# A change to a kernel

A Trainium2 kernel in raw Bass. Each change is traced through the code before it is run; then its result is given, and at the end why.

## The inputs

From the reference program:

~~~python
D_MODEL = 1024
BATCH = 1
SEQ = 1024
DEPTH = 1
N_ATT_HEADS = 8
ATT_HEAD_DIM = 128
KV_LORA = 256
IDX_HEADS = 8
IDX_DIM = 64
TOPK_MAX = 256
Q_BLOCK = 128
N_RET_HEADS = 4
RET_QK_DIM = 128
RET_V_DIM = 256
RET_CHUNK = 128
N_GROUPS = 4
EXPERTS_PER_GROUP = 4
N_EXPERTS = N_GROUPS * EXPERTS_PER_GROUP
EXPERT_FF = 256
TOP_K_EXPERTS = 2
EPS = 1e-6
ATT_Q_W = N_ATT_HEADS * ATT_HEAD_DIM
RET_QK_W = N_RET_HEADS * RET_QK_DIM
RET_V_W = N_RET_HEADS * RET_V_DIM
SPLITS = (ATT_Q_W, KV_LORA, IDX_HEADS * IDX_DIM, IDX_DIM, IDX_HEADS,
          RET_QK_W, RET_QK_W, RET_V_W, RET_V_W, D_MODEL, D_MODEL)
IN_WIDTH = sum(SPLITS)
kernel_name = "hybrid_dsa_retention_hmoe_block"
_drawn_inputs = setup_inputs
def setup_inputs(seed: int = 0) -> dict:
    key = jax.random.key(seed)
    ks = jax.random.split(key, 24)
    L = DEPTH
    f32 = jnp.float32
    def nrm(k, shape, fan_in):
        return jax.random.normal(k, shape, f32) * (fan_in ** -0.5)
    def gain(k, shape):
        return 1.0 + 0.02 * jax.random.normal(k, shape, f32)
    return {
        "x": jax.random.normal(ks[0], (BATCH, SEQ, D_MODEL), f32),
        "norm1_g": gain(ks[1], (L, D_MODEL)),
        "w_in": nrm(ks[2], (L, D_MODEL, IN_WIDTH), D_MODEL),
        "kv_norm_g": gain(ks[3], (L, KV_LORA)),
        "w_kv_up": nrm(ks[4], (L, KV_LORA, 2 * ATT_HEAD_DIM), KV_LORA),
        "q_norm_g": gain(ks[5], (L, ATT_HEAD_DIM)),
        "k_norm_g": gain(ks[6], (L, ATT_HEAD_DIM)),
        "idx_k_norm_g": gain(ks[7], (L, IDX_DIM)),
        "ret_norm_g": gain(ks[8], (L, N_RET_HEADS, RET_V_DIM)),
        "w_att_branch": nrm(ks[9], (L, ATT_Q_W, D_MODEL), ATT_Q_W),
        "w_ret_branch": nrm(ks[10], (L, RET_V_W, D_MODEL), RET_V_W),
        "w_out": nrm(ks[11], (L, D_MODEL, D_MODEL), D_MODEL),
        "norm2_g": gain(ks[12], (L, D_MODEL)),
        "w_group_router": nrm(ks[13], (L, D_MODEL, N_GROUPS), D_MODEL),
        "b_group_router": 0.01 * jax.random.normal(ks[14], (L, N_GROUPS), f32),
        "w_expert_router": nrm(ks[15], (L, D_MODEL, N_EXPERTS), D_MODEL),
        "b_expert_router": 0.01 * jax.random.normal(ks[16], (L, N_EXPERTS), f32),
        "w_exp_gate": nrm(ks[17], (L, N_EXPERTS, D_MODEL, EXPERT_FF), D_MODEL),
        "w_exp_up": nrm(ks[18], (L, N_EXPERTS, D_MODEL, EXPERT_FF), D_MODEL),
        "w_exp_down": nrm(ks[19], (L, N_EXPERTS, EXPERT_FF, D_MODEL), EXPERT_FF),
    }
def setup_inputs(seed=0):
    import zlib
    import numpy as np
    out = dict(_drawn_inputs(seed))
    spreads = {}
    factors = {'kv_norm_g': 4.135,
     'q_norm_g': 4.737,
     'k_norm_g': 7.95,
     'ret_norm_g': 21.436,
     'b_group_router': 15.638,
     'b_expert_router': 45.068,
     'norm2_g': 6.763}
    for name, (base, spread) in spreads.items():
        noise = np.random.default_rng([zlib.crc32(name.encode()), seed]).standard_normal(out[name].shape)
        drawn = base * np.exp(spread * noise) if base else spread * noise
        out[name] = __import__('jax').numpy.asarray(drawn.astype(out[name].dtype))
    for name, factor in factors.items():
        out[name] = (out[name] * factor).astype(out[name].dtype)
    return out
~~~

## The kernel

This version passes the check below. Parts that the changes do not touch are left out, as marked.

~~~python
from contextlib import ExitStack
import numpy as np
import concourse.bass as bass
from concourse import mybir
ALU = mybir.AluOpType
ACT = mybir.ActivationFunctionType
F32 = mybir.dt.float32
F32R = mybir.dt.float32r
I32 = mybir.dt.int32
U32 = mybir.dt.uint32
X = mybir.AxisListType.X
P = 128
S = 1024
D = 1024
NT = S // P
KT = D // P
HA, DH = 8, 128
# ... lines 18 to 20 left out
HR, DK, DV = 4, 128, 256
NG, EPG, NE, FF = 4, 4, 16, 256
# ... lines 23 to 25 left out
BANK = 512
# ... lines 27 to 82 left out
class Banks:
# ... lines 84 to 87 left out
        self.at = {}
    def use(self, name, bank, n=1):
        before = sorted({self.released[b] for b in range(bank, bank + n)} - {None})
        self.count[bank] += 1
        for b in range(bank, bank + n):
            self.released[b] = (bank, self.count[bank])
        self.at[name] = (bank, self.count[bank], before)
    def col(self, name):
        return self.at[name][0] * BANK
    def wait_free(self, eng, name):
        for b, n in self.at[name][2]:
            eng.wait_ge(self.free[b], n)
    def wait_full(self, eng, name):
        eng.wait_ge(self.full[self.at[name][0]], self.at[name][1])
    def wait_read(self, eng, name):
        eng.wait_ge(self.free[self.at[name][0]], self.at[name][1])
    def filled(self, inst, name):
        inst.then_inc(self.full[self.at[name][0]], 1)
    def read(self, inst, name):
        inst.then_inc(self.free[self.at[name][0]], 1)
# ... lines 108 to 120 left out
        self.n, self.half, self.parity = n, n // 2, n % 2
# ... lines 122 to 131 left out
def program(nc, w, scratch, out):
    ctx = ExitStack()
    with ctx:
        def sem(name):
            return ctx.enter_context(nc.semaphore(name))
# ... lines 137 to 148 left out
        small = sb("small", [P, 512])
# ... lines 150 to 157 left out
        n_hi = sb("n_hi", [P, KT, S], F32R)
        n_lo = sb("n_lo", [P, KT, S], F32R)
        NR, NH = 4, 4
# ... lines 161 to 163 left out
        w_hi = [sb(f"w_hi{i}", [P, BANK], F32R) for i in range(NH)]
        w_lo = [sb(f"w_lo{i}", [P, BANK], F32R) for i in range(NH)]
# ... lines 166 to 196 left out
        ro = r1t("ro", [P, NT, DV], 11008)
        gate = r1t("gate", [P, NT, 2 * DV], 13056)
        rT = r1t("rT", [P, S], 17408)
        rT_odd = [sb("rT_odd0", [P, BANK], at=up_at), r1t("rT_odd1", [P, BANK], 18432)]
# ... lines 201 to 214 left out
        c11_kept = r1t("c11_kept", [P, 4, BANK], 13312)
        prob = [r1t(f"prob{i}", [P, S], 4096 + i * S) for i in range(4)]
        pT = r1t("pT", [P, NT, 2, 4 * P], 8192)
# ... lines 218 to 266 left out
        q_dram, att_dram, ret_dram = scratch["q"], scratch["att"], scratch["ret"]
# ... lines 268 to 273 left out
        hi_ready, lo_ready, chunk_used = sem("hi_ready"), sem("lo_ready"), sem("chunk_used")
# ... lines 275 to 282 left out
        sT_done, state_done, ret_stored = sem("sT_done"), sem("state_done"), sem("ret_stored")
        o_mu, o_var, o_rstd, o_done = sem("o_mu"), sem("o_var"), sem("o_rstd"), sem("o_done")
# ... lines 285 to 307 left out
        def cols(src, c0, n, at=0):
# ... lines 309 to 359 left out
        ga, gb = number["ga"] * KT, number["gb"] * KT
        products = [("gb", 0), ("gb", 1)] + [(name, g) for name in REST for g in range(2)]
# ... lines 362 to 368 left out
        for c, (i, k) in enumerate(chunks):
# ... lines 370 to 372 left out
            elif k == KT - 1:
# ... lines 374 to 380 left out
        bk = Banks(full, free)
        def use_block(name):
            for b in range(8):
                bk.use((name, b), b)
        for k in range(KT):
            bk.use(("xT", 0, k), k)
        for b in range(4):
            bk.use(("kv", b), b)
        for k in range(KT):
            bk.use(("xT", 1, k), 4 + k % 4)
        for b in range(4, 8):
            bk.use(("kv", b), b)
        use_block("qi")
        for j in range(2):
            for half in range(2):
                bk.use(("cT", j, half), 2 * j + half)
        for half in range(2):
            bk.use(("kiT", half), 4 + half)
        for i in range(4):
            bk.use(("kvu", i), i)
        KT_TILE = 6
        for t in range(2, NT):
            if t == KT_TILE:
                for half in range(2):
                    bk.use(("kT", half), 6 + half)
            for h in range(HI):
                bk.use(("idx", t, h), 2 * ((h + (3 if t < KT_TILE else 0)) % 4), 2)
        def use_phase1(h):
            for half in range(2):
                bk.use(("krow", h, half), half)
            for half in range(2):
                bk.use(("sc", h, half), 2 + half)
            for i in range(4):
                bk.use(("kvs", h, i), 4 + i)
        def use_phase2(h):
            for i in range(4):
                bk.use(("ro", h, i), i)
# ... lines 418 to 424 stand in the diff
            if name == "ga":
                for g in range(2):
                    bk.use(("qT", 0, g), 2 + g)
            for f in range(4):
                bk.use((name, 4 + f), 4 + f)
# ... lines 430 to 436 stand in the diff
        STEPS = NT * HA
# ... lines 438 to 459 stand in the diff
        for t in range(NT):
            bk.use(("wo0", t), t)
        for t in range(4):
            bk.use(("wo1a", t), t)
        for t in range(NT):
            bk.use(("hT", t, 0), 4 + t % 4)
        for t in range(4, NT):
            bk.use(("wo1b", t), t)
        for t in range(4):
            bk.use(("hT", t, 1), t % 2)
        for g in range(2):
            bk.use(("rt", g), 2 + g)
        for t in range(4, NT):
            bk.use(("hT", t, 1), t % 2)
        bk.use(("lgt",), 4)
        bk.use(("rank",), 6)
        bk.use(("token",), 7)
        bk.use(("p_slot",), 6)
        B_XT, B_GU, B_AT, B_Y = 0, 2 * BANK, 3 * BANK, 4 * BANK
        def bank(name, n=BANK):
            c = bk.col(name)
            return ps[:, c:c + n]
        def used(c):
            if isinstance(used_at[c], int):
                return chunk_used, used_at[c]
# ... lines 485 to 492 left out
        block = ctx.enter_context(nc.Block())
        @block.sync
        def _(sp):
            def load_chunk(c):
                for slot_at, piece, _, before in raws[c]:
                    if before >= 0:
                        sp.wait_ge(lo_ready, before + 1)
# ... lines 500 to 507 left out
            for c in range(ga + 4):
# ... lines 509 to 513 left out
            def load_q(t):
                if t >= 2:
                    bk.wait_full(sp, ("qT", t - 2, 1))
# ... lines 517 to 519 left out
                bk.wait_full(sp, ("ro", HR - 2 + t, 3))
                rows = qrow[t][:].rearrange("p h d -> p (h d)")[:, 0:(1 + t) * BANK]
                sp.dma_start(rows, q_dram[t * P:(t + 1) * P, 0:(1 + t) * BANK]).then_inc(q_in[t], 16)
            sp.wait_ge(q0_stored, 16 * NT)
            load_q(0)
            for c in range(ga + 4, ga + KT):
# ... lines 526 to 528 left out
            for c in range(gb, gb + NR - 1):
                load_chunk(c)
            load_q(2)
            kept_rows = [n2_dram[i * 4 * P:(i + 1) * 4 * P, 0:BANK].rearrange("(f p) s -> p f s", p=P) for i in range(2)]
            for f in range(4):
                bk.wait_read(sp, ("ga", f))
            sp.dma_start(kept_rows[0], u1_kept[:]).then_inc(u1_out, 16)
# ... lines 536 to 541 stand in the diff
                if t == NT - 1:
                    bk.wait_read(sp, ("lg", HA * (NT - 1) - 1))
                    for c in range(gb + NR - 1, gb + NR + NH - 1):
                        load_chunk(c)
                for g in range(2):
                    bk.wait_read(sp, ("pv", t, g))
                sp.dma_start(att_dram.rearrange("(h p) s -> p h s", p=P)[:, :, t * P:(t + 1) * P],
# ... lines 549 to 551 left out
            load_chunk(gb + KT - 1)
# ... lines 553 to 556 left out
            for c in range(gb + KT, number["ba0"] * KT):
                load_chunk(c)
            sp.wait_ge(ret_stored, 48 * HR)
            for n, (name, k) in enumerate(act_chunks):
# ... lines 561 to 563 left out
                else:
                    sp.wait_ge(lo_ready, (number["m7"] + 1) * KT)
                src = att_dram if name[:2] == "ba" else ret_dram
# ... lines 567 to 578 left out
            def load_weights(b, j, e, **new):
                if j == 2:
                    rows = w["w_down"][bass.ds(e * FF, FF), :].rearrange("(p k) n -> p (k n)", p=P)
                    sp.dma_start(e_raw[b][2][:], rows, **new).then_inc(ew_in[b][2], 16)
                    return
                for at, src in ((0, w["w_gate"]), (FF, w["w_up"])):
                    rows = src[bass.ds(e * D, D), :].rearrange("(p k) f -> p (k f)", p=P)[:, j * 1024:(j + 1) * 1024]
                    sp.dma_start(e_raw[b][j][:, at * 4:at * 4 + 1024], rows, **new).then_inc(ew_in[b][j], 16)
# ... lines 587 to 626 left out
        @block.tensor
        def _(pe):
            mm, tr = nc.tensor.matmul, nc.tensor.transpose
            def three(out, a, b, first, last, skip=False):
                mm(out, a[0], b[0], start=first, stop=False, skip_group_check=skip)
                mm(out, a[0], b[1], start=False, stop=False, skip_group_check=skip)
                return mm(out, a[1], b[0], start=False, stop=last, skip_group_check=skip)
            def turn_q(t, g):
                pe.wait_ge(q_scaled, t + 1)
                bk.wait_free(pe, ("qT", t, g))
# ... lines 637 to 657 stand in the diff
                            bk.wait_free(pe, (name, b))
                        fs, ts = slice(f * P, (f + 1) * P), slice(q[1] * BANK, (q[1] + 1) * BANK)
                        at = 4 * q[0] + k % 4
                        last = three(bank((name, b)), (w_hi[c % NH][:, fs], w_lo[c % NH][:, fs]), (n_hi[:, at, ts], n_lo[:, at, ts]),
                                     starts and k % 4 == 0, k % 4 == 3, skip=True)
                        if k % 4 == 3:
                            bk.filled(last, (name, b))
                        elif f == 3:
                            last.then_inc(chunk_used, 1)
            def gemm(name):
# ... lines 668 to 673 left out
                for k in range(KT):
                    c = i * KT + k
                    pe.wait_ge(lo_ready, c + 1)
# ... lines 677 to 679 left out
                    wh, wl = w_hi[c % NH], w_lo[c % NH]
                    for b in range(8):
# ... lines 682 to 685 left out
                        if kind == "R":
                            t = slice(b * P, (b + 1) * P)
                            last = three(o[:, :width], (n_hi[:, k, t], n_lo[:, k, t]),
                                         (wh[:, :width], wl[:, :width]), f, l)
                        elif kind in ("C", "A") or b < 4:
                            fs = slice(b // 2 * P, (b // 2 + 1) * P)
                            ts = slice(b % 2 * BANK, (b % 2 + 1) * BANK)
                            act = (a_hi[n % 2][:, ts], a_lo[n % 2][:, ts]) if kind == "A" else (n_hi[:, k, ts], n_lo[:, k, ts])
                            last = three(o, (wh[:, fs], wl[:, fs]), act, f, l)
                        else:
                            for s in range(2):
                                t = slice((2 * (b - 4) + s) * P, (2 * (b - 4) + s + 1) * P)
                                last = three(o[:, s * DV:(s + 1) * DV], (n_hi[:, k, t], n_lo[:, k, t]),
                                             (wh[:, 2 * DK:], wl[:, 2 * DK:]), f and s == 0, l, skip=True)
                        if l:
                            bk.filled(last, (name, b))
                        elif b == 7:
                            last.then_inc(chunk_used, 1)
# ... lines 704 to 706 left out
            for t in range(4):
                pe.wait_ge(xn_done, t + 1)
                for k in range(KT):
                    last = turn_x(0, k, t)
                    if t == 3:
                        bk.filled(last, ("xT", 0, k))
            def turn_second(ks):
                pe.wait_ge(xn_done, NT)
                for k in ks:
# ... lines 716 to 718 left out
                    bk.filled(last, ("xT", 1, k))
            def kv_rows(k, tiles):
                c = number["kv"] * KT + k
                pe.wait_ge(lo_ready, c + 1)
                for b in tiles:
# ... lines 724 to 730 left out
                    elif b == 7:
                        last.then_inc(chunk_used, 1)
# ... lines 733 to 768 left out
            def turn_k():
                pe.wait_ge(k_n, NT)
                for half in range(2):
# ... lines 772 to 774 left out
                    bk.filled(last, ("kT", half))
# ... lines 776 to 778 left out
            for t in range(2, NT):
# ... lines 780 to 782 left out
                for h in range(HI):
# ... lines 784 to 786 left out
                    s = slice(h % 2 * DI, (h % 2 + 1) * DI)
                    for k0 in range(0, nk, BANK):
                        n = min(BANK, nk - k0)
                        qs, ks = slice(t * P, (t + 1) * P), slice(k0, k0 + n)
                        last = three(ps[:, c + k0:c + k0 + n], (qiT_hi[s, h // 2, qs], qiT_lo[h // 2][s, qs]),
                                     (kiT_hi[s, ks], kiT_lo[s, ks]), True, True)
                    bk.filled(last, name)
            def phase1(h):
                for half in range(2):
# ... lines 796 to 800 left out
                    for t in range(4):
                        cs = slice((4 * half + t) * P, (4 * half + t + 1) * P)
                        last = tr(bank(name)[:, t * P:(t + 1) * P], rkT[:, cs], ident)
                    bk.filled(last, name)
                for half in range(2):
                    name = ("sc", h, half)
                    bk.wait_free(pe, name)
                    for t in range(4):
                        cs = slice((4 * half + t) * P, (4 * half + t + 1) * P)
                        last = mm(bank(name)[:, t * P:(t + 1) * P], rkT[:, cs], rqT[h % 2][:, cs], start=True, stop=True)
                    bk.filled(last, name)
                for half in range(2):
                    pe.wait_ge(free[half], bk.at[("krow", h, half)][1])
                for i in range(4):
                    name = ("kvs", h, i)
                    bk.wait_free(pe, name)
                    for s in range(2):
                        c = 2 * i + s
                        if c < NT - 1:
                            last = mm(bank(name)[:, s * DV:(s + 1) * DV], krow[:, c, :], rv[h % 2][:, c, :], start=True, stop=True)
                    bk.filled(last, name)
            def phase2(h):
                pe.wait_ge(sT_done, h + 1)
                pe.wait_ge(state_done, h + 1)
                for i in range(4):
                    name = ("ro", h, i)
                    bk.wait_free(pe, name)
                    for s in range(2):
                        c = 2 * i + s
                        o = bank(name)[:, s * DV:(s + 1) * DV]
# ... lines 831 to 833 left out
                    bk.filled(last, name)
            def turn(h):
                pe.wait_ge(o_done, h + 1)
                for j in range(2):
                    for half in range(2):
                        name = ("rT", h, j, half)
                        bk.wait_free(pe, name)
                        for t in range(4):
                            last = tr(bank(name)[:, t * P:(t + 1) * P], ro[:, 4 * half + t, j * P:(j + 1) * P], ident)
# ... lines 843 to 849 stand in the diff
                    name = ("lg", m)
                    bk.wait_free(pe, name)
                    if h % 4 == 0:
                        bk.wait_read(pe, ("qT", t, h // 4))
                    c = bk.col(name)
                    for k0 in range(0, nk, BANK):
                        n = min(BANK, nk - k0)
                        last = three(ps[:, c + k0:c + k0 + n].rearrange("p (t k) -> p t k", k=P),
                                     (qT_hi[t % 2][:, h, :], (qT_lo[t % 2] if t else qT_lo_first)[h // 4][:, h % 4, :]),
                                     (kT_hi[:, k0:k0 + n].rearrange("p (t k) -> p t k", k=P), kT_lo[:, k0 // P:(k0 + n) // P]), True, True)
                    bk.filled(last, name)
                if LAG <= m < STEPS + LAG:
                    t, h = divmod(m - LAG, HA)
                    pe.wait_ge(p_done, m - LAG + 1)
                    for i in range(t // 4 + 1):
                        name = ("pT", m - LAG, i)
# ... lines 866 to 868 left out
                        bk.filled(last, name)
                if pv_at(m):
                    t, g, part = pv_at(m)
                    name = ("pv", t, g)
                    if part == 0:
                        bk.wait_free(pe, name)
                        for i in range(t // 4 + 1):
                            bk.wait_read(pe, ("pT", HA * t + 4 * g + 3, i))
                    for kt in range(part * (t + 1) // 4, (part + 1) * (t + 1) // 4):
                        last = mm(bank(name), kvu[:, kt, DH:2 * DH], pT[:, kt, g], start=kt == 0, stop=kt == t)
                    if part == 3:
                        bk.filled(last, name)
                if q_turned_at(m):
                    turn_q(*q_turned_at(m))
            for name in [b[0] for b in blocks[number["gb"]:number["wo0"]]]:
                gemm(name)
            def turn_h(t, c):
# ... lines 886 to 890 left out
                bk.filled(last, name)
            def logits(g, c):
# ... lines 893 to 900 left out
                if c == 1:
                    bk.filled(last, name)
# ... lines 903 to 910 left out
            def gemm_out(name, between):
                tiles = OUT_TILES[name]
                for k in range(KT):
                    n = number[name] * KT + k
                    pe.wait_ge(lo_ready, n + 1)
                    if name == "wo0":
                        pe.wait_ge(mix_lo, 2 * (k + 1))
                    for t in tiles:
# ... lines 919 to 924 left out
                        elif t == tiles[-1]:
                            last.then_inc(chunk_used, 1)
# ... lines 927 to 931 left out
            def last_rows():
                def step(t, k):
                    n = number["wo1b"] * KT + k
                    ts = slice(t * P, (t + 1) * P)
                    if t == 4:
                        pe.wait_ge(lo_ready, n + 1)
# ... lines 938 to 942 left out
                    elif t == NT - 1:
                        last.then_inc(chunk_used, 1)
# ... lines 945 to 1051 left out
        def _(act):
            seq = Seq(act, s_act)
            A = nc.scalar.activation
            def hi(c):
                if c >= len(chunks):
                    return
                width = width_of(c)
                if c in summed:
                    act.wait_ge(sums_done, summed.index(c) + 1)
                else:
                    act.wait_ge(w_in[raws[c][0][0]], landed[c])
                if c >= NH:
                    act.wait_ge(*used(c - NH))
                nc.scalar.copy(w_hi[c % NH][:, :width], split_from(c)[:, :width]).then_inc(hi_ready, 1)
# ... lines 1066 to 1151 left out
            def out_gate(p):
                if p:
                    act.wait_ge(o_done, 2 * p)
# ... lines 1155 to 1160 left out
            def out_head(h):
                if h == 2:
                    act.wait_ge(q0_stored, 16 * NT)
                for b in range(8):
# ... lines 1165 to 1168 left out
                    elif b < 4:
# ... lines 1170 to 1172 left out
                    bk.read(nc.scalar.copy(dst, bank(name)), name)
            def out_q(b):
                places = [qrow[t][:, 4:8].rearrange("p h d -> p (h d)") if b == 1 and t == 0 else (qst1 if b else qst0)[t][:]
                          for t in range(NT)]
                for t in range(NT):
                    name = (f"q{b}", t)
                    bk.wait_full(act, name)
                    bk.read(nc.scalar.copy(places[t], bank(name)), name)
# ... lines 1181 to 1183 left out
            def square_q0(t):
                for h in range(4):
                    col = S_QR + HA * t + h
# ... lines 1187 to 1193 left out
            def out_phase1(h):
                for half in range(2):
                    name = ("krow", h, half)
                    bk.wait_full(act, name)
                    bk.read(A(krow[:, 4 * half:4 * half + 4, :].rearrange("p t d -> p (t d)"), bank(name), ACT.Identity,
                              scale=cst[:, K_KD + h:K_KD + h + 1]), name)
                for half in range(2):
                    name = ("sc", h, half)
                    bk.wait_full(act, name)
                    bk.read(nc.scalar.copy(sT[:, 4 * half:4 * half + 4, :].rearrange("p t d -> p (t d)"), bank(name)), name)
                for i in range(4):
# ... lines 1205 to 1207 left out
                    bk.read(nc.scalar.copy(state[:, 2 * i:2 * i + m, :].rearrange("p t d -> p (t d)"), bank(name, m * DV)), name)
            def out_phase2(h):
                if h:
                    act.wait_ge(full[7], bk.at[("rT", h - 1, 1, 1)][1])
                for i in range(4):
                    name = ("ro", h, i)
                    bk.wait_full(act, name)
                    for s in range(2):
                        c = 2 * i + s
                        inst = A(ro[:, c, :], bank(name)[:, s * DV:(s + 1) * DV], ACT.Identity,
                                 scale=cst[:, K_QD + h:K_QD + h + 1], accum_out=small[:, 96 + c:97 + c])
                        bk.read(inst, name) if s else seq(inst)
            def out_stats(h):
                act.wait_ge(o_mu, h + 1)
                for c in range(NT):
                    inst = A(junk2[:], ro[:, c, :], ACT.Square, bias=small[:, 104 + c:105 + c], accum_out=small[:, 112 + c:113 + c])
                    seq(inst) if c < NT - 1 else inst.then_inc(o_var, 1)
                act.wait_ge(o_var, h + 1)
            def out_turn(h):
                for j in range(2):
                    dst = [r[:] for r in rT_odd] if j else [rT[:, 0:BANK], rT[:, BANK:]]
                    if h:
                        act.wait_ge(ret_stored, 48 * h)
                    for half in range(2):
                        name = ("rT", h, j, half)
                        bk.wait_full(act, name)
                        bk.read(A(dst[half], bank(name), ACT.Identity,
                                  scale=gains[:, GRT + 2 * h + j:GRT + 2 * h + j + 1]), name)
# ... lines 1236 to 1241 stand in the diff
                    else:
                        act.dma_start(rows, rT[:]).then_inc(ret_stored, 16)
            def out_block(name):
                for k in range(KT):
                    hi(number[name] * KT + k + NH - 1)
                    if name == "gate1":
                        square_q0(k)
                kind, i = name[:-1], int(name[-1])
                {"gate": out_gate, "head": out_head, "q": out_q}[kind](i)
                if name == "q1":
                    hi(ga + NH - 1)
            def out_qT(t, g):
                name = ("qT", t, g)
# ... lines 1255 to 1258 left out
                nc.scalar.copy(qT_hi[t % 2][:, 4 * g:4 * g + 4, :].rearrange("p h q -> p (h q)"), bank(name)).then_inc(qT_hi_done, 1)
            def out_first(name):
                hi(ga + NH)
                out_stats(3)
                for c in range(ga + NH + 1, ga + KT):
                    hi(c)
# ... lines 1265 to 1272 stand in the diff
                    out_stats(1)
# ... lines 1274 to 1279 stand in the diff
                    bk.wait_read(act, ("lg", m))
                    A(prob[h % 4][:, :nk], prob[h % 4][:, :nk], ACT.Exp, bias=small[:, 128 + h:129 + h],
                      scale=-1.0, accum_out=small[:, 144 + h:145 + h]).then_inc(ex_done, 1)
                if pv_at(m) and pv_at(m)[2] == 3:
# ... lines 1284 to 1289 stand in the diff
                        act.wait_ge(att_stored[t % 2], 16 * (t // 2))
                    bk.read(nc.scalar.copy(aT[t % 2][:, 4 * g:4 * g + 4, :].rearrange("p h q -> p (h q)"), bank(name)), name)
                if q_turned_at(m - 1):
                    out_qT(*q_turned_at(m - 1))
                if LAG - 1 <= m < STEPS + LAG - 1:
                    t, h = divmod(m - LAG + 1, HA)
                    g = h // 4
                    for i in range(t // 4 + 1):
                        name = ("pT", m - LAG + 1, i)
                        bk.wait_full(act, name)
                        n = min(4, t + 1 - 4 * i)
                        if m == LAG - 1:
# ... lines 1302 to 1304 left out
                        bk.read(nc.scalar.copy(pT[:, 4 * i:4 * i + n, g, h % 4 * P:(h % 4 + 1) * P],
# ... lines 1306 to 1316 left out
            def turned_sum(n, k):
                q, at = ((0, 1), (0, 0), (1, 0), (0, 1))[n], f_sum[(1, 0, 0, 1)[n]]
                act.wait_ge(t_built, 4 * (0, 0, 1, 2)[n] + k + 1)
                if n:
                    act.wait_ge(*used(gb + (3, 7, 15)[n - 1]))
                nc.scalar.copy(n_hi[:, 4 * q[0] + k, q[1] * BANK:(q[1] + 1) * BANK], at[:, k]).then_inc(t_hi, 1)
            def out_product(j):
                name, g = products[j]
                for f in range(4):
                    nb = (name, 4 * g + f)
                    if j == 0:
                        bk.wait_full(act, ("gb", f))
                        bk.read(nc.scalar.copy(sig[3][:, f, 0:BANK], bank(("gb", f))), ("gb", f))
                    if j == 1:
                        bk.wait_full(act, ("gb", 4 + f))
                        bk.read(A(sig[2][:, f, 0:BANK], bank(("gb", 4 + f)), ACT.Sigmoid), ("gb", 4 + f))
# ... lines 1333 to 1342 left out
            for c in range(6 * KT):
                if c >= 4 and c % 4 == 0:
                    out_product(c // 4 - 1)
                hi(gb + c + NH - 1)
                for n, first in enumerate((4, 8, 18, 25)):
                    if first <= c < first + 4:
                        turned_sum(n, c - first)
# ... lines 1350 to 1352 left out
            def mix_part(m):
                act.wait_ge(mixed, m + 1)
                f, hs = m // 2, slice(m % 2 * BANK, (m % 2 + 1) * BANK)
                nc.scalar.copy(n_hi[:, f, hs], sig[2 + f // 4][:, f % 4, hs]).then_inc(mix_hi, 1)
# ... lines 1357 to 1484 left out
        def _(dve):
# ... lines 1486 to 1522 left out
            for b in range(8):
                dve.wait_ge(qi_hi_done, b + 1)
                hs = slice(b % 2 * BANK, (b % 2 + 1) * BANK)
                bk.read(V.tensor_tensor(qiT_lo[b // 2][:, hs], bank(("qi", b)), qiT_hi[:, b // 2, hs].bitcast(F32), ALU.subtract), ("qi", b))
            for half in range(2):
                dve.wait_ge(ki_hi_done, half + 1)
                hs = slice(half * BANK, (half + 1) * BANK)
                bk.read(V.scalar_tensor_tensor(kiT_lo[:, hs], bank(("kiT", half)), gains[:, GKI:GKI + 1], kiT_hi[:, hs].bitcast(F32),
                                               ALU.mult, ALU.subtract), ("kiT", half))
            def lo_kT():
                for half in range(2):
                    name = ("kT", half)
                    dve.wait_ge(kT_hi_done, half + 1)
                    bk.read(V.scalar_tensor_tensor(kT_lo[:, 4 * half:4 * half + 4], bank(name).rearrange("p (t k) -> p t k", k=P), gains[:, GK:GK + 1],
# ... lines 1537 to 1558 left out
            def out_phase1(h):
                for half in range(2):
                    bk.wait_read(dve, ("sc", h, half))
                V.tensor_tensor(sT[:], sT[:], cst[:, K_RM + h * P:K_RM + (h + 1) * P].unsqueeze(1).to_broadcast([P, NT, P]),
                                ALU.mult).then_inc(sT_done, 1)
                for i in range(4):
                    bk.wait_read(dve, ("kvs", h, i))
                for c in range(1, NT - 1):
                    inst = V.scalar_tensor_tensor(state[:, c, :], state[:, c - 1, :], GC[h], state[:, c, :], ALU.mult, ALU.add)
                    if c == NT - 2:
# ... lines 1569 to 1580 stand in the diff
                    src = qrow[t][:, 4:8] if t == 0 else qst1[t][:].rearrange("p (h d) -> p h d", d=DH)
                    if t:
                        dve.wait_ge(q_squares, t)
                    seq(V.tensor_tensor(q_sq[:], src, src, ALU.mult))
                    V.tensor_reduce(small[:, S_QR + HA * t + 4:S_QR + HA * (t + 1)], q_sq[:], X, ALU.add).then_inc(q_squares, 1)
            def take_rounds(sc, first, end):
                for r in range(first, end):
# ... lines 1588 to 1590 left out
            for t in range(NT):
                nk = (t + 1) * P
                sc = dist[:, tile_off(t):tile_off(t) + nk]
                if nk <= TOPK:
# ... lines 1595 to 1597 left out
                    continue
# ... lines 1599 to 1603 left out
            def out_qT(t, g):
                if (t, g) == (0, 0):
                    dve.wait_ge(q1_stored, 16 * (NT - 1))
                if (t, g) == (1, 1):
                    dve.wait_ge(ret_stored, 48 * HR)
                dve.wait_ge(qT_hi_done, 2 * t + g + 1)
                name = ("qT", t, g)
                bk.read(V.tensor_tensor((qT_lo[t % 2] if t else qT_lo_first)[g][:].rearrange("p h q -> p (h q)"), bank(name),
                                        qT_hi[t % 2][:, 4 * g:4 * g + 4, :].rearrange("p h q -> p (h q)").bitcast(F32), ALU.subtract), name)
# ... lines 1613 to 1626 stand in the diff
                    name = ("lg", m)
                    bk.wait_full(dve, name)
                    c = bk.col(name)
                    if m >= 4:
                        for i in range((m - 4) // HA // 4 + 1):
                            bk.wait_full(dve, ("pT", m - 4, i))
                    bk.read(V.tensor_tensor_reduce(out=prob[h % 4][:, :nk], in0=ps[:, c:c + nk], in1=dist[:, tile_off(t):tile_off(t) + nk],
                                                   scale=-(2.0 ** -(h + 1)), scalar=3e38, op0=ALU.add, op1=ALU.min,
                                                   accum_out=small[:, 128 + h:129 + h]), name)
                if m >= 1:
                    t, h = divmod(m - 1, HA)
                    nk = (t + 1) * P
                    dve.wait_ge(ex_done, m)
# ... lines 1640 to 1645 stand in the diff
                if n >= len(act_chunks):
                    return
                dve.wait_ge(a_hi_ready, n + 1)
                V.tensor_tensor(a_lo[n % 2][:], a_raw[n % 2][:], a_hi[n % 2][:].bitcast(F32), ALU.subtract).then_inc(a_lo_ready, 1)
            def sub(out, a, b):
                return V.tensor_tensor(out, a, b, ALU.subtract)
# ... lines 1652 to 1673 left out
            def n_part(r, q, k):
                return [n[:, 4 * r + k, q * BANK:(q + 1) * BANK].bitcast(F32) for n in (n_hi, n_lo)]
# ... lines 1676 to 1692 left out
            def turned_lo_sum(n, k):
# ... lines 1694 to 1696 left out
                sub(n_lo[:, 4 * q[0] + k, q[1] * BANK:(q[1] + 1) * BANK], at[:, k], hi_part).then_inc(t_lo, 1)
                dve.wait_ge(t_lo, 4 * n + k + 1)
            def out_product(j):
                name, g = products[j]
                for f in range(4):
# ... lines 1702 to 1704 left out
                    if out is None:
                        continue
# ... lines 1707 to 1709 left out
                    elif name == "m6":
                        bk.wait_read(dve, ("gb", f))
# ... lines 1712 to 1874 left out
            for j, part in enumerate((p_hi, p_lo)):
                inst = V.tensor_tensor(tile_p[:, :, j, :], tile_hot, part[:].bitcast(F32).unsqueeze(2).to_broadcast([P, NS, 32]), ALU.mult)
# ... lines 1877 to 1931 left out
        def _(pool):
# ... lines 1933 to 1936 left out
            def rstd(dst, src, n, width, last=None):
                seq(G.tensor_scalar(dst, src, 1.0 / width, EPS, ALU.mult, ALU.add))
                inst = G.tensor_tensor(dst, dst, nhalf.to_broadcast([P, n]), ALU.pow)
# ... lines 1940 to 1943 left out
            def lo(c):
# ... lines 1945 to 1948 left out
                G.tensor_tensor(w_lo[c % NH][:, :width], split_from(c)[:, :width], w_hi[c % NH][:, :width].bitcast(F32),
                                ALU.subtract).then_inc(lo_ready, 1)
# ... lines 1951 to 1969 left out
            def scale_q(t0, n):
                qr = small[:, S_QR + HA * t0:S_QR + HA * (t0 + n)]
                rstd(qr, qr, n * HA, DH)
                qr = qr.rearrange("p (t h) -> p t h", h=HA)
                pool.wait_ge(rest_in, 16)
                seq(G.tensor_tensor(qr, qr, cst[:, K_SI:K_SI + HA].unsqueeze(1).to_broadcast([P, n, HA]), ALU.mult))
            def scale_rows(t):
                pool.wait_ge(q_in[t % 2], 16 * (t // 2 + 1))
                G.tensor_tensor(qrow[t % 2][:], qrow[t % 2][:], small[:, S_QR + HA * t:S_QR + HA * (t + 1)].unsqueeze(2).to_broadcast([P, HA, DH]),
                                ALU.mult).then_inc(q_scaled, 1)
# ... lines 1980 to 1984 left out
            def run_states(h, cs):
                for i in range(4):
                    bk.wait_read(pool, ("kvs", h, i))
                for c in cs:
                    seq(G.tensor_scalar(stmp[:], state[:, c - 1, :], GC[h], 0.0, ALU.mult, ALU.add))
                    inst = G.tensor_tensor(state[:, c, :], state[:, c, :], stmp[:], ALU.add)
# ... lines 1991 to 1995 left out
            def means(h):
                for i in range(4):
                    bk.wait_read(pool, ("ro", h, i))
                G.tensor_scalar(small[:, 104:112], small[:, 96:104], -1.0 / DV, 0.0, ALU.mult, ALU.add).then_inc(o_mu, 1)
            def scales(h):
                pool.wait_ge(o_var, h + 1)
                rstd(small[:, 120:128], small[:, 112:120], NT, DV, (o_rstd, 1))
                pool.wait_ge(o_rstd, h + 1)
            def norm_rows(cs):
                for c in cs:
                    inst = G.tensor_scalar(ro[:, c, :], ro[:, c, :], small[:, 104 + c:105 + c], small[:, 120 + c:121 + c], ALU.add, ALU.mult)
                seq(inst)
            def gate_rows(h):
                G.tensor_tensor(ro[:], ro[:], gate[:, :, h % 2 * DV:(h % 2 + 1) * DV], ALU.mult).then_inc(o_done, 1)
            norm_in, states_in = {"q0": 0, "gate1": 1, "q1": 2}, {"head1": 0, "q0": 1, "head3": 2, "q1": 3}
            def out_block(name):
                for k in range(KT):
                    lo(number[name] * KT + k + NH - 1)
                    if name in norm_in:
# ... lines 2015 to 2019 left out
                        if k == 2:
                            gate_rows(norm_in[name])
# ... lines 2022 to 2028 left out
                if name == "q1":
                    lo(ga + NH - 1)
            def out_first(name):
                pool.wait_ge(q0_squares, NT)
                pool.wait_ge(q_squares, 1)
                scale_q(0, 1)
                scale_rows(0)
                means(3)
                pool.wait_ge(q_squares, 2)
                scale_q(1, 1)
                lo(ga + NH)
# ... lines 2040 to 2048 stand in the diff
                if what == "first":
                    out_first(m)
                if what == "phase2" and m < 3:
                    means(m)
            for t in range(2, NT):
                scale_rows(t)
            pool.wait_ge(p_done, STEPS)
            for c in range(gb, gb + NH - 1):
                lo(c)
            def rstd2(g):
                gs = slice(4 * g, 4 * g + 4)
# ... lines 2060 to 2063 left out
            for b in blocks[number["gb"]:number["wo1b"]]:
                ahead(b[0])
            for k in range(KT):
                lo(number["wo1b"] * KT + k + NH - 1)
# ... lines 2068 to 2104 left out
def kernel(**inputs):
# ... lines 2106 to 2130 left out
    scratch = {n: nc.dram_tensor(f"{n}_dram", (S, D), F32, kind=SCRATCH).ap() for n in ("q", "att", "ret", "n2")}
# ... lines 2132 to 2135 left out
~~~

## The check

Each version is built for the chip and then run in the instruction-level simulator with its race detector on. The run must end, and the outputs must be finite and agree with the reference within bounds. A version can fail by a data race, a semaphore race, a deadlock, NaN or inf, wrong values, a read of memory that it has not written, or a refusal by the build. The simulator fills memory that was never written with NaN and refuses most reads of bytes that still belong to an earlier tile.

## Change 1, to the kernel above

~~~diff
--- before.py
+++ after.py
@@ -418,7 +418,7 @@
         def use_turn(h):
             for j in range(2):
                 for half in range(2):
-                    bk.use(("rT", h, j, half), (0 if h == HR - 1 else 4) + 2 * j + half)
+                    bk.use(("rT", h, j, half), 4 + 2 * j + half)
         def use_first(name):
             for f in range(4):
                 bk.use((name, f), 4 + f)
@@ -430,7 +430,7 @@
         ret_order = [("block", "gate0"), ("block", "head0"), ("phase1", 0), ("block", "head1"), ("phase2", 0),
                      ("phase1", 1), ("block", "q0"), ("turn", 0), ("phase2", 1), ("block", "gate1"), ("turn", 1),
                      ("block", "head2"), ("phase1", 2), ("block", "head3"), ("phase2", 2), ("phase1", 3),
-                     ("block", "q1"), ("turn", 2), ("phase2", 3), ("first", "ga"), ("turn", 3)]
+                     ("block", "q1"), ("turn", 2), ("phase2", 3), ("first", "ga")]
         for what, n in ret_order:
             {"block": use_block, "phase1": use_phase1, "phase2": use_phase2, "turn": use_turn, "first": use_first}[what](n)
         SQ_ACT = range(NT - 1)
@@ -438,22 +438,28 @@
         LAG = 3
         def q_turned_at(m):
             t, h = divmod(m, HA)
-            at = (3, 5) if t == 0 else (1, 4)
+            if m in (6, 8):
+                return 1, (m - 6) // 2
+            if t == 0:
+                return None
+            at = (2, 4) if t == 1 else (1, 4)
             return (t + 1, at.index(h)) if h in at and t + 1 < NT else None
         def pv_at(m):
             if LAG + 4 <= m < STEPS + LAG + 4:
                 (t, h) = divmod(m - LAG - 4, HA)
                 return t, h // 4, h % 4
         for m in range(STEPS + LAG + 4):
+            if m == HA:
+                use_turn(HR - 1)
             if m < STEPS:
-                bk.use(("lg", m), 2 * (m % 2), 2)
+                bk.use(("lg", m), 2 * (m % 2), 1 if m < 3 * HA else 2)
             if LAG <= m < STEPS + LAG:
                 for i in range((m - LAG) // HA // 4 + 1):
-                    bk.use(("pT", m - LAG, i), 4 + i)
+                    bk.use(("pT", m - LAG, i), 1 if m < 2 * HA else 4 + i)
             if pv_at(m) and pv_at(m)[2] == 0:
-                bk.use(("pv", *pv_at(m)[:2]), 6)
+                bk.use(("pv", *pv_at(m)[:2]), 3 if m < 2 * HA else 6)
             if q_turned_at(m):
-                bk.use(("qT", *q_turned_at(m)), 7)
+                bk.use(("qT", *q_turned_at(m)), 3 if m < HA else 7)
         use_first("gb")
         for name in [b[0] for b in blocks[number["m6"]:number["wo0"]]]:
             use_block(name)
@@ -536,6 +542,13 @@
             for f in range(4):
                 bk.wait_read(sp, ("ga", 4 + f))
             sp.dma_start(kept_rows[1], c11_kept[:]).then_inc(c11_out, 16)
+            rows = [ret_dram[(2 * (HR - 1) + j) * P:(2 * (HR - 1) + j + 1) * P, :] for j in range(2)]
+            for half in range(2):
+                bk.wait_read(sp, ("rT", HR - 1, 0, half))
+            sp.dma_start(rows[0], rT[:]).then_inc(ret_stored, 16)
+            for half in range(2):
+                bk.wait_read(sp, ("rT", HR - 1, 1, half))
+                sp.dma_start(rows[1][:, half * BANK:(half + 1) * BANK], rT_odd[half][:]).then_inc(ret_stored, 16)
             for t in range(NT):
                 if t + 3 < NT:
                     load_q(t + 3)
@@ -637,21 +650,33 @@
                 for s in range(4):
                     last = tr(bank(("qT", t, g))[:, s * P:(s + 1) * P], qrow[t % 2][:, 4 * g + s, :], ident)
                 bk.filled(last, ("qT", t, g))
+            def gate_pair(m):
+                for n in range(3 * m, min(3 * m + 3, 16)):
+                    k, f = 4 + n // 4, n % 4
+                    c = ga + k
+                    if f == 0:
+                        pe.wait_ge(lo_ready, c + 1)
+                    if k == 4:
+                        bk.wait_free(pe, ("ga", 4 + f))
+                    fs = slice(f * P, (f + 1) * P)
+                    last = three(bank(("ga", 4 + f)), (w_hi[c % NH][:, fs], w_lo[c % NH][:, fs]), (n_hi[:, k, 0:BANK], n_lo[:, k, 0:BANK]),
+                                 False, k == 7, skip=True)
+                    if k == 7:
+                        bk.filled(last, ("ga", 4 + f))
+                    elif f == 3:
+                        last.then_inc(chunk_used, 1)
             def product(name):
                 i = number[name]
                 starts = name in ("m6", "m5")
                 q = {"m6": (0, 1), "m7": (0, 0), "m4": (1, 0), "m5": (0, 1), "m3": (1, 1)}.get(name)
                 turns = {"m6": 0, "m7": 4, "m4": 8, "m5": 12}
-                for k in range(KT):
+                for k in range(4 if name == "ga" else KT):
                     c = i * KT + k
                     pe.wait_ge(lo_ready, c + 1)
                     if name in turns and k < 4:
                         pe.wait_ge(t_lo, turns[name] + k + 1)
                     if name in FIRST:
                         q, starts = (k // 4, 0), k < 4
-                    if name == "ga" and k == 4:
-                        for g in range(2):
-                            turn_q(0, g)
                     for f in range(4):
                         b = 4 * (k // 4) + f
                         if k % 4 == 0:
@@ -843,7 +868,13 @@
                         bk.filled(last, name)
             for what, n in ret_order:
                 {"block": gemm, "phase1": phase1, "phase2": phase2, "turn": turn, "first": product}[what](n)
+            for g in range(2):
+                turn_q(0, g)
             for m in range(STEPS + LAG + 4):
+                if m < HA:
+                    gate_pair(m)
+                if m == HA:
+                    turn(HR - 1)
                 if m < STEPS:
                     t, h = divmod(m, HA)
                     nk = (t + 1) * P
@@ -1236,6 +1267,8 @@
                     for half in range(2):
                         bk.wait_read(act, ("rT", h, j, half))
                     rows = ret_dram[(2 * h + j) * P:(2 * h + j + 1) * P, :]
+                    if h == HR - 1:
+                        continue
                     if j:
                         for half in range(2):
                             act.dma_start(rows[:, half * BANK:(half + 1) * BANK], dst[half]).then_inc(ret_stored, 16)
@@ -1265,8 +1298,6 @@
                 out_qT(0, 0)
                 out_qT(0, 1)
                 A(small[:, 497:498], small[:, 500:501], ACT.Exp)
-                for c in range(gb, gb + NH - 1):
-                    hi(c)
             for what, m in ret_order:
                 {"block": out_block, "phase1": out_phase1, "phase2": out_phase2, "turn": out_turn, "first": out_first}[what](m)
                 if what == "phase2" and m == 1:
@@ -1274,6 +1305,11 @@
                 if what == "phase1" and m in (1, 3):
                     out_stats(m - 1)
             for m in range(STEPS + LAG + 4):
+                if m == HA:
+                    out_turn(HR - 1)
+                if m == HA + 1:
+                    for c in range(gb, gb + NH - 1):
+                        hi(c)
                 if m < STEPS:
                     t, h = divmod(m, HA)
                     nk = (t + 1) * P
@@ -1284,6 +1320,8 @@
                     t, g, _ = pv_at(m)
                     name = ("pv", t, g)
                     bk.wait_full(act, name)
+                    if t == 0 and g == 0:
+                        act.wait_ge(o_done, HR)
                     if t == 1 and g == 0:
                         act.wait_ge(ret_stored, 48 * HR)
                     if t >= 2 and g == 0:
@@ -1569,12 +1607,16 @@
                         inst.then_inc(state_done, 1)
                     else:
                         seq(inst)
+            def norm_row(c):
+                return V.tensor_scalar(ro[:, c, :], ro[:, c, :], small[:, 104 + c:105 + c], small[:, 120 + c:121 + c], ALU.add, ALU.mult)
+            def gate_rows(h):
+                V.tensor_tensor(ro[:], ro[:], gate[:, :, h % 2 * DV:(h % 2 + 1) * DV], ALU.mult).then_inc(o_done, 1)
             def out_phase2(h):
                 dve.wait_ge(o_rstd, h + 1)
                 for c in range(NT):
-                    inst = V.tensor_scalar(ro[:, c, :], ro[:, c, :], small[:, 104 + c:105 + c], small[:, 120 + c:121 + c], ALU.add, ALU.mult)
+                    inst = norm_row(c)
                 seq(inst)
-                V.tensor_tensor(ro[:], ro[:], gate[:, :, h % 2 * DV:(h % 2 + 1) * DV], ALU.mult).then_inc(o_done, 1)
+                gate_rows(h)
             def out_q1():
                 for t in range(NT):
                     bk.wait_read(dve, ("q1", t))
@@ -1613,14 +1655,16 @@
             for f in range(4):
                 bk.wait_full(dve, ("ga", f))
                 bk.read(V.tensor_copy(u1_kept[:, f], bank(("ga", f))), ("ga", f))
-            out_phase2(3)
             out_qT(0, 0)
             out_qT(0, 1)
-            dve.wait_ge(o_done, HR)
-            for f in range(4):
-                bk.wait_full(dve, ("ga", 4 + f))
-                bk.read(V.tensor_copy(c11_kept[:, f], bank(("ga", 4 + f))), ("ga", 4 + f))
+            dve.wait_ge(o_rstd, HR)
             for m in range(STEPS + 1):
+                if m == HA:
+                    gate_rows(HR - 1)
+                    dve.wait_ge(o_done, HR)
+                    for f in range(4):
+                        bk.wait_full(dve, ("ga", 4 + f))
+                        bk.read(V.tensor_copy(c11_kept[:, f], bank(("ga", 4 + f))), ("ga", 4 + f))
                 if m < STEPS:
                     t, h = divmod(m, HA)
                     nk = (t + 1) * P
@@ -1640,6 +1684,10 @@
                     seq(V.reciprocal(small[:, 152 + h % 2:153 + h % 2], small[:, 144 + h:145 + h]))
                     V.tensor_scalar(prob[h % 4][:, :nk], prob[h % 4][:, :nk], small[:, 152 + h % 2:153 + h % 2], None, ALU.mult).then_inc(p_done, 1)
                     dve.wait_ge(p_done, m)
+                if m < HA - 1:
+                    norm_row(m)
+                elif m == HA - 1:
+                    seq(norm_row(m))
                 if q_turned_at(m - 1):
                     out_qT(*q_turned_at(m - 1))
             def a_part(n):
@@ -2040,9 +2088,9 @@
                 scales(3)
                 for c in range(ga + NH + 1, ga + KT):
                     lo(c)
+                scale_rows(1)
                 pool.wait_ge(q_squares, NT)
                 scale_q(2, NT - 2)
-                scale_rows(1)
             for what, m in ret_order:
                 if what == "block":
                     out_block(m)
~~~

### Trace

1. Hunks, in order.
   - `use_turn`: head 3's rT tiles go from banks 0-3 to 4-7.
   - `ret_order`: loses ("turn", 3).
   - `q_turned_at`: qT(1,0) at m=6, qT(1,1) at m=8, t=1 turns at h=2,4. Bank plan: lg one bank for m<24; pT in bank 1 and pv in bank 3 for m<16; qT in bank 3 for m<8; `use_turn(3)` at m=8.
   - SP: stores head 3's rT rows, `ret_stored` +48.
   - PE: `gate_pair` runs ga chunks 4-7 inside m<6; `product("ga")` stops at k=3; `turn_q(0,g)` follows; `turn(3)` at m=8.
   - ACT: `out_turn(3)` at m=8 without its DMAs; hi(gb..gb+2) at m=9; a new `o_done` wait.
   - DVE: one `norm_row` per step for m=0..7; gate_rows(3) and the c11 copies at m=8.
   - Pool: `scale_rows(1)` earlier.

2. Bank plan against issue order. In a step, `use` runs turn, lg, pT, pv, qT; PE issues the same order. Bank 3 runs ro(3,3), qT(0,1), qT(1,0) at m=6, pv(0,0) at 7, pv(0,1) at 11, pv(1,0) at 15. Bank 7 runs ga(3), ga(7), rT(3,1,1), qT(1,1) at 8, qT(2,0) at 10. Each `wait_free` names its predecessor. lg fits one bank up to m=23: t=2 gives nk=384. At m=24 nk=512 and two banks are claimed; `before` then includes pT(12) in bank 1, so the old user is waited for. Counts agree.

3. Does `gate_pair` accumulate correctly? n runs 0-2, 3-5, ..., 15 at m=5: sixteen products, k=4..7. Its `start` is False, as `starts = k < 4` made it before, so c11 adds onto u1. The Trainium skill's PSUM page says a matmul without first_mm adds where the bit is set, and a first_mm in that bank clears it. Between ga(f) and ga(4+f), PE writes only banks 0-3: lg in 0/2, pT in 1, qT and pv in 3. The k=4 `wait_free` makes DVE's u1 read precede. `at` was 4*(k//4)+k%4 = k and ts was 0:BANK; both match. `chunk_used` still rises at k=4,5,6 before any gb chunk.

4. Can the feed of those chunks stall? lo(ga+5..7) on Pool follows scales(3), hence `o_var` from ACT's out_stats(3); hi(ga+7) needs chunk ga+3, finished in `product`. None waits on the m loop. SP's first three gb loads wait at most on ga lows.

5. Is there a cycle around m=8? ACT step 7 waits for pT(5), which PE fills in step 8 after `turn(3)`. `turn(3)` needs `o_done` = 4 and ga(4..7) read, both at the head of DVE step 8. DVE step 7 needs ex_done 7 (ACT step 6) and qT_hi_done 3. The latter is ACT's out_qT(1,0), in step 7 before its pT wait, whose exp(7) needs only lg(7), read by DVE earlier in its own step 7. PE fills lg(7) in step 7 after lg(5) is read. So DVE reaches step 8, PE turns, fills pT(5), and ACT proceeds to `out_turn(3)`. PE's turn_q(1,1) waits for bank 7, freed by that `out_turn`. No cycle.

6. Then DVE step 9, out_qT(1,1), waits for `ret_stored` 192. ACT's three earlier heads give 144; SP gives 16+32. SP first passes the ga(4+f) reads (DVE step 8) and rT reads (ACT step 8), none behind DVE step 9. PE step 10's turn_q(2,0) may stall on bank 7 meanwhile, but the DMA needs nothing from PE. load_q(3), now behind those DMAs on SP, waits qT(1,1) full and is first needed in t=2. It holds.

7. Could `ret_stored` be ambiguous? In `out_turn(3)` ACT waits 144 at j=0 before writing rT; SP's increments come only after those rT reads are signalled. The second 144 wait is already met. 192 is the total of all twelve DMAs at 16 each, so it is unambiguous.

8. SBUF overlaps in the r1 region: ro 11008-13055, gate 13056-17151, c11_kept 13312-15359, prob 4096-8191, pT from 8192 with 1024 per kt. While ro and gate are live (to m=8), pT writes only kt=0, up to 9215; kt=2 from 10240 starts at t=2, long after `turn(3)`. prob misses both. c11 overlays gate: gate_rows(3) precedes it, closed by `dve.wait_ge(o_done, HR)`. rT at 17408 is held for the DMA; aT[1] waits `ret_stored`, aT[0] waits `o_done` and sits after ACT's `out_turn(3)`.

9. qT_hi[1] and qT_lo[1][0] are written at step 7, now before gate_rows(3). If either lay over ro or gate that would corrupt it. Their declarations are left out, so nothing printed shows an overlap.

10. pT kt=5 begins at 13312, over c11_kept, so its store must finish before t=5. The wait on `c11_out` is not printed; the three lines under `if m == LAG - 1:` are left out. Held at m=2 it would deadlock, since c11 is now copied at step 8. `u1_out` there would be harmless. No printed line decides it.

11. Norm ops: `dve.wait_ge(o_rstd, HR)` precedes norm_row(0); small columns 104-127 do not meet 128-153 of the softmax. Row 7 ends in `seq`, before gate_rows, as the old loop did. The operands are SBUF throughout.

12. hi(gb..gb+2) at ACT step 9 needs used(ga+4..6), done by PE step 5; left in out_first they would have blocked ACT. scale_rows(1) follows scale_q(1,1), whose last op is sequenced, and q_in[1]. The moved waits have their producers.

13. Weighing: the traced dependencies close. The riskiest access is c11_kept over gate, closed by the `o_done` wait after gate_rows(3). What remains is the unseen placement of `c11_out` and qT tile addresses; a deadlock would be the likeliest failure. The forecast is a pass.

Verdict before the run: it passes the check (chance of passing: 69 in 100).

### Result

The version passed the check.

## Why change 1 passed

A near version deadlocked:

~~~text
DeadlockException: Deadlock detected!
simulate(): machine quiescent with 25 timeline(s) still parked — deadlock:
  core 0 I-12096: parked on SemWait { wait: SyncWait { sync_type: semaphore, id: 112, ant_name: Some("bank_full1"), wait_mode: sem_ge_imm, wait_value: Some(28), wait_reg: None }, receive_overhead_ns: 8 }
  core 0 I-15016: parked on SemWait { wait: SyncWait { sync_type: semaphore, id: 113, ant_name: Some("bank_full2"), wait_mode: sem_ge_imm, wait_value: Some(39), wait_reg: None }, receive_overhead_ns: 11 }
[cut]
~~~

From that version to this one:

~~~diff
--- before.py
+++ after.py
@@ -543,4 +543,11 @@
                 bk.wait_read(sp, ("ga", 4 + f))
             sp.dma_start(kept_rows[1], c11_kept[:]).then_inc(c11_out, 16)
+            rows = [ret_dram[(2 * (HR - 1) + j) * P:(2 * (HR - 1) + j + 1) * P, :] for j in range(2)]
+            for half in range(2):
+                bk.wait_read(sp, ("rT", HR - 1, 0, half))
+            sp.dma_start(rows[0], rT[:]).then_inc(ret_stored, 16)
+            for half in range(2):
+                bk.wait_read(sp, ("rT", HR - 1, 1, half))
+                sp.dma_start(rows[1][:, half * BANK:(half + 1) * BANK], rT_odd[half][:]).then_inc(ret_stored, 16)
             for t in range(NT):
                 if t + 3 < NT:
@@ -645,5 +652,5 @@
                 bk.filled(last, ("qT", t, g))
             def gate_pair(m):
-                for n in (2 * m, 2 * m + 1):
+                for n in range(3 * m, min(3 * m + 3, 16)):
                     k, f = 4 + n // 4, n % 4
                     c = ga + k
@@ -1261,4 +1268,6 @@
                         bk.wait_read(act, ("rT", h, j, half))
                     rows = ret_dram[(2 * h + j) * P:(2 * h + j + 1) * P, :]
+                    if h == HR - 1:
+                        continue
                     if j:
                         for half in range(2):
@@ -1297,6 +1306,7 @@
                     out_stats(m - 1)
             for m in range(STEPS + LAG + 4):
+                if m == HA:
+                    out_turn(HR - 1)
                 if m == HA + 1:
-                    out_turn(HR - 1)
                     for c in range(gb, gb + NH - 1):
                         hi(c)
~~~

The weakest place is bank 7 around m = 8. `turn(HR - 1)` fills ("rT", 3, 1, 1) there, and the same PE step ends with `turn_q(1, 1)`, whose `wait_free` needs ACT to have read that tile. ACT's step 8 ends by waiting for pT(6), which PE fills only in step 9. So `out_turn(HR - 1)` must precede that wait on ACT. `if m == HA: out_turn(HR - 1)` does this.

The near version put the call under `if m == HA + 1`. ACT stopped at pT(6) in step 8, before the reads that free bank 7; PE stopped at `turn_q(1, 1)`, before pT(6). The message fits. By the printed `use` calls bank 1 has 21 uses before the loop, so pT(0) is 22 and pT(6) is 28, the value awaited on "bank_full1". Bank 2 has 34, qT(0, 0) the last, so lg(1) is 35 and lg(9) is 39, the "bank_full2" value. I-12096 is thus likely ACT, and I-15016 likely DVE, held behind PE. PE's own wait falls in the cut part.

The rule comes from the code: each engine issues in order, and a bank is reused only after its previous tile is read.

On a chip. No chip run of this version is shown, and a pass in the simulator leaves that open.

The trace in hindsight. The forecast was right. Step 5 decided it: ACT waits pT(5) in its step 7, PE fills it after `turn(3)`, and bank 7 is "freed by that `out_turn`". It did not ask how late that call could stand; one step later closes the cycle. Step 3 is wrong in one detail: `use_first` puts qT(0, 0) in bank 2, not in bank 3; that PE writes only banks 0-3 there still holds. Step 12 overstates when it says the gb copies left in `out_first` would have blocked ACT: with three products a step, PE finishes chunk ga+6 at the head of its step 3, before anything there waits on ACT's loop, so the printed lines show a delay and no deadlock. Step 13 named c11_kept over gate as the riskiest access, while the near run broke at the bank 7 handover. Steps 9 and 10 rested on left-out lines, the qT tile addresses and the `c11_out` wait. The pass settles both for this simulator run: no overlap was reported, and no `c11_out` wait blocked the loop.

To carry over. When a PSUM read moves into a software-pipelined loop, list what its engine waits for before that read, and check that the producer reaches each without first needing the bank the read frees.
